# Two-layer decoder: LRU, memory and dilated attention, gated feed-forward

A Trainium2 kernel in raw Bass, and a series of changes to it. Each change is traced through the code, then its result is given.

SP streams 760 weight units through a ring of four `raw` slots; ACT rounds each unit to `w_hi` and DVE writes the remainder to `w_lo`. PE multiplies every unit in three parts (`w_hi` with `a_hi`, `w_hi` with `a_lo`, `w_lo` with `a_hi`) into the two `gemm_ps` accumulators, while `side_ps` serves transposes, gates and attention. ACT and DVE drain each chunk, and activations are kept as high and low halves in `xT`, `mix` and `mid`. In the feed-forward stage ACT puts the Silu of one chunk in `piece[:, 0, :]`, DVE multiplies it with the next chunk into `piece[:, 1, :]`, and the two engines split that into `mid_hi` and `mid_lo`. Engines are ordered only by counting semaphores such as `S.lo_done`, `S.unit_used` and `S.chunk_drained`.

## The inputs

The reference program's inputs, by name, type and shape:

~~~text
x: float32 [1, 256, 2048]
mem: float32 [1, 256, 2048]
mem_norm_g: float32 [2048]
a_pre_mix_g: float32 [1, 2048]
a_post_mix_g: float32 [1, 2048]
a_pre_ffn_g: float32 [1, 2048]
a_post_ffn_g: float32 [1, 2048]
a_w_in: float32 [1, 2048, 3584]
a_conv_w: float32 [1, 4, 1536]
a_conv_b: float32 [1, 1536]
a_gate_a_w: float32 [1, 12, 128, 128]
a_gate_a_b: float32 [1, 1536]
a_gate_x_w: float32 [1, 12, 128, 128]
a_gate_x_b: float32 [1, 1536]
a_lambda: float32 [1, 1536]
a_w_mem_kv: float32 [1, 2048, 1024]
a_w_out: float32 [1, 2048, 2048]
a_w_ffn_in: float32 [1, 2048, 11264]
a_w_ffn_out: float32 [1, 5632, 2048]
kv_norm_g: float32 [2048]
w_kv_shared: float32 [2048, 3072]
b_pre_mix_g: float32 [1, 2048]
b_post_mix_g: float32 [1, 2048]
b_pre_ffn_g: float32 [1, 2048]
b_post_ffn_g: float32 [1, 2048]
b_w_in: float32 [1, 2048, 2048]
b_w_mem_kv: float32 [1, 2048, 1024]
b_w_out: float32 [1, 2048, 2048]
b_w_ffn_in: float32 [1, 2048, 11264]
b_w_ffn_out: float32 [1, 5632, 2048]
~~~

## The kernel

This version passes the check below. Parts that the changes do not touch are left out, as marked.

~~~python
from contextlib import ExitStack
import concourse.bass as bass
import numpy as np
from concourse import mybir
F32 = mybir.dt.float32
F32R = mybir.dt.float32r
ALU = mybir.AluOpType
ACT = mybir.ActivationFunctionType
AX = mybir.AxisListType
P = 128
D = 2048
SEQ = 256
N_MEM = 256
TT = SEQ // P
KT = D // P
HEADS_M = 4
HEADS_D = 12
LRU_BLOCKS = 12
TAPS = 4
D_FF = 5632
FKT = D_FF // P
COLS = 512
FT = COLS // P
UK = 2
UNIT = UK * COLS
RING = 4
CU = KT // UK
FCU = FKT // UK
EPS = 1e-6
SCALE = float(P) ** -0.5
LRU_C = 8.0
DIL = (1, 4, 16)
GROUPS = len(DIL)
PER_GROUP = HEADS_D // GROUPS
FAR = 1e30
MIX_ORDER = [12, 13, 14, 15] + list(range(12))
STAGES = (("memA", 2, CU), ("memB", 2, CU), ("qmA", 1, CU), ("xg", 6, CU), ("outA", 4, CU),
          ("ffn_inA", 22, CU), ("ffn_outA", 4, FCU), ("qmB", 1, CU), ("kv", 6, CU), ("qB", 3, CU),
          ("outB", 4, CU), ("ffn_inB", 22, CU), ("ffn_outB", 4, FCU))
UNIT0, CHUNK0 = {}, {}
_u = _c = 0
for _name, _chunks, _units in STAGES:
    UNIT0[_name], CHUNK0[_name] = _u, _c
    _u += _chunks * _units
    _c += _chunks
N_UNITS = _u
class Sems:
    def __init__(self, sem):
        self.consts_in = sem("consts_in")
        self.gates_in = sem("gates_in")
        self.mem_in = sem("mem_in")
        self.x_in = sem("x_in")
        self.post_g_in = sem("post_g_in")
        self.out_stored = sem("out_stored")
        self.hi_done = sem("hi_done")
        self.lo_done = sem("lo_done")
        self.unit_used = sem("unit_used")
        self.chunk_drained = sem("chunk_drained")
        self.y_scaled = sem("y_scaled")
        self.sq_summed = sem("sq_summed")
        self.var_ready = sem("var_ready")
        self.std_ready = sem("std_ready")
        self.rstd_ready = sem("rstd_ready")
        self.h_new = sem("h_new")
        self.hn_ready = sem("hn_ready")
        self.tp_ready = sem("tp_ready")
        self.t_ready = sem("t_ready")
        self.xhi_ready = sem("xhi_ready")
        self.xT_ready = sem("xT_ready")
        self.pads_zero = sem("pads_zero")
        self.lru_abs = sem("lru_abs")
        self.lru_ez = sem("lru_ez")
        self.lru_c = sem("lru_c")
        self.conv_done = sem("conv_done")
        self.gates_done = sem("gates_done")
        self.gates_drained = sem("gates_drained")
        self.decay_ready = sem("decay_ready")
        self.ratio_ready = sem("ratio_ready")
        self.sqrt_done = sem("sqrt_done")
        self.scan_y = sem("scan_y")
        self.y_hi = sem("y_hi")
        self.y_ready = sem("y_ready")
        self.mid_hi_done = sem("mid_hi_done")
        self.mid_lo_done = sem("mid_lo_done")
        self.att_s = sem("att_s")
        self.att_mx = sem("att_mx")
        self.att_exp = sem("att_exp")
        self.att_p = sem("att_p")
        self.att_pt = sem("att_pt")
        self.att_ptc = sem("att_ptc")
        self.att_o = sem("att_o")
        self.m_hi = sem("m_hi")
        self.m_ready = sem("m_ready")
        self.dil_s = sem("dil_s")
        self.dil_mx = sem("dil_mx")
        self.dil_exp = sem("dil_exp")
        self.dil_p = sem("dil_p")
        self.dil_pt = sem("dil_pt")
        self.dil_ptc = sem("dil_ptc")
        self.dil_o = sem("dil_o")
        self.d_hi = sem("d_hi")
        self.d_ready = sem("d_ready")
        self.dve_step = sem("dve_step")
        self.far_in = sem("far_in")
def units_by(c):
    for name, chunks, units in STAGES:
        if c <= CHUNK0[name] + chunks:
            return UNIT0[name] + units * (c - CHUNK0[name])
NORM_GAINS = (1, 1, 1, 2, 1)
GROUP0 = [4 * n for n in range(5)]
TURN0 = [4 * sum(NORM_GAINS[:n]) for n in range(5)]
def build(nc, stream, x, mem, gains, lru, gate_w, post_g, dist, ident_in, out):
    with ExitStack() as ctx:
        def sb(name, shape, dt=F32):
            return ctx.enter_context(nc.sbuf_tensor(name, shape, dt))
        S = Sems(lambda name: ctx.enter_context(nc.semaphore(name)))
        landed = [ctx.enter_context(nc.semaphore(f"landed{s}")) for s in range(RING)]
        raw = sb("raw", [P, RING, UNIT])
        w_hi = sb("w_hi", [P, RING, UNIT], F32R)
        w_lo = sb("w_lo", [P, RING, UNIT], F32R)
        h = sb("h", [P, TT, D])
        piece = sb("piece", [P, 2, TT * COLS])
        kT_B = sb("kT_B", [P, HEADS_M, N_MEM])
        v_B = sb("v_B", [P, 2, COLS])
        ident = sb("identity", [P, P])
        gain = sb("gain", [P, 6, KT])
        lr = sb("lr", [P, 8, LRU_BLOCKS])
        lc = sb("lc", [P, 8, LRU_BLOCKS])
        st = sb("st", [P, 64])
        x_size, m_size = 2 * KT * SEQ * 4, 2 * FKT * SEQ * 4
        x_at = (nc.sbuf_base + 31) // 32 * 32
        sb("area", [P, (x_size + m_size) // 4])
        m_at = x_at + x_size
        def at(name, shape, offset, dt=F32):
            return nc.alloc_sbuf_tensor_at(name, shape, dt, offset=offset)
# ... lines 136 to 161 left out
        gemm_ps = [ctx.enter_context(nc.psum_tensor(f"gemm_ps{i}", [P, 1024], F32)) for i in range(2)]
        side_ps = [ctx.enter_context(nc.psum_tensor(f"side_ps{i}", [P, 1024], F32)) for i in range(2)]
        block = ctx.enter_context(nc.Block())
        def norm_plan(n):
            to_x, to_m = (xT_hi, xT_lo), (mix_hi, mix_lo)
            return ((yg, ((0, *to_m),)), (h, ((1, *to_x),)), (h, ((2, *to_x),)),
                    (h, ((3, *to_x), (4, *to_m))), (h, ((5, *to_x),)))[n]
        def ssq(n):
            return st[:, 2 * n:2 * n + 2]
        def rstd(n):
            return st[:, 10 + 2 * n:12 + 2 * n]
        def y_ssq(layer_stage):
            return st[:, 32:40]
        def y_rstd():
            return st[:, 40:42]
        mx, nmx, zz, rz = st[:, 44:46], st[:, 46:48], st[:, 48:50], st[:, 50:52]
        @block.sync
        def _(sp):
            for s in range(RING):
                sp.dma_start(raw[:, s, :], stream[s]).then_inc(landed[s], 16)
            with sp.Fori(1, N_UNITS // RING) as i:
                for s in range(RING):
                    sp.wait_ge(S.lo_done, i * RING + (s + 1 - RING))
                    sp.dma_start(raw[:, s, :], stream[bass.ds(i * RING + s, 1)].rearrange("a p n -> (a p) n")
                                 ).then_inc(landed[s], 16)
            for t in range(TT):
                sp.wait_ge(S.h_new, 3 * TT + t + 1)
                sp.dma_start(out[t * P:(t + 1) * P, :], h[:, t, :]).then_inc(S.out_stored, 16)
            sp.wait_ge(S.out_stored, 16 * TT)
        @block.gpsimd
        def _(pool):
            pool.dma_start(ident[:], ident_in).then_inc(S.consts_in, 16)
            pool.dma_start(gain[:].rearrange("p a b -> p (a b)"), gains).then_inc(S.consts_in, 16)
            pool.dma_start(lr[:].rearrange("p a b -> p (a b)"), lru).then_inc(S.consts_in, 16)
            pool.memset(xbp[:, :, 0:TAPS - 1], 0.0).then_inc(S.pads_zero, 1)
            pool.dma_start(gw[:].rearrange("p a b -> p (a b)"), gate_w).then_inc(S.gates_in, 16)
            for n, name in enumerate(("outA", "ffn_outA", "outB", "ffn_outB")):
                pool.wait_ge(S.unit_used, UNIT0["qB" if name == "outB" else name])
                pool.dma_start(pg[:], post_g[n:n + 1, :].to_broadcast([P, D])).then_inc(S.post_g_in, 16)
                if name == "ffn_outA":
                    pool.wait_ge(S.unit_used, UNIT0["qmB"])
                    pool.dma_start(far[:].rearrange("p a b -> p (a b)"), dist).then_inc(S.far_in, 16)
        @block.tensor
        def _(pe):
            def unit(n, slot, feature, acts, kts, first, last, pair):
                a_hi, a_lo = acts
                acc = gemm_ps[pair]
                pe.wait_ge(S.lo_done, n + 1)
                for k, kt in enumerate(kts):
                    tiles = FT if feature else TT
                    for t in range(tiles):
                        w = slice(k * COLS + (t * P if feature else 0), k * COLS + (t * P + P if feature else COLS))
                        for part, (w_part, a_part) in enumerate(((w_hi, a_hi), (w_hi, a_lo), (w_lo, a_hi))):
                            begin = first and k == 0 and part == 0
                            end = last and k == UK - 1 and part == 2
                            if feature:
                                mm = pe.matmul(acc[:, t * SEQ:(t + 1) * SEQ], w_part[:, slot, w], a_part[:, kt, :],
                                               start=begin and t % 2 == 0, stop=end, skip_group_check=True)
                            else:
                                mm = pe.matmul(acc[:, t * COLS:(t + 1) * COLS], a_part[:, kt, t * P:(t + 1) * P],
                                               w_part[:, slot, w], start=begin, stop=end)
                mm.then_inc(S.unit_used, 1)
                return mm
            def chunk(n, c, base, pair, feature, acts, kts, before=None, after=None):
                if not isinstance(c, int) or c >= 2:
                    pe.wait_ge(S.chunk_drained, c - 1)
                units = len(kts) // UK
                for u in range(units):
                    if before:
                        before(u)
                    unit(n + u, (base + u) % RING, feature, acts, kts[UK * u:UK * u + UK], u == 0,
                         u == units - 1, pair)
                    if after and u % RING == RING - 1:
                        after(u // RING)
            def wait_xT(norm, g=0):
                def before(u):
                    if u % 2 == 0:
                        pe.wait_ge(S.xT_ready, TURN0[norm] + NORM_GAINS[norm] * (u // 2) + g + 1)
                return before
            def norm_transposes(n):
                if n == 0:
                    pe.wait_ge(S.consts_in, 48)
                for q in range(4):
                    pe.wait_ge(S.hn_ready, GROUP0[n] + q + 1)
                    if GROUP0[n] + q >= 2:
                        m, qq = (n, q - 2) if q >= 2 else (n - 1, q + 2)
                        pe.wait_ge(S.t_ready, TURN0[m] + NORM_GAINS[m] * (qq + 1))
                    for k in range(4):
                        for t in range(TT):
                            tr = pe.transpose(side_ps[q % 2][:, k * SEQ + t * P:k * SEQ + (t + 1) * P],
                                              piece[:, q % 2, t * COLS + k * P:t * COLS + (k + 1) * P], ident[:])
                    tr.then_inc(S.tp_ready, 1)
            def mem_head(layer, head, step):
                q, kT, v = ((q_A, kT_A, v_A), (q_B, kT_B, v_B))[layer]
                n = HEADS_M * layer + head
                ps = side_ps[0]
                if step == 0:
                    if head == 0:
                        pe.wait_ge(S.chunk_drained, CHUNK0[("qmA", "qmB")[layer]] + 1)
                    if n:
                        pe.wait_ge(S.m_ready, n)
                    for t in range(TT):
                        mm = pe.matmul(ps[:, t * N_MEM:(t + 1) * N_MEM], q[:, head, t * P:(t + 1) * P],
                                       kT[:, head, :], start=True, stop=True)
                    mm.then_inc(S.att_s, 1)
                elif step == 1:
                    pe.wait_ge(S.att_p, n + 1)
                    for k in range(2):
                        for t in range(TT):
                            mm = pe.transpose(ps[:, COLS + k * SEQ + t * P:COLS + k * SEQ + (t + 1) * P],
                                              piece[:, 0, t * N_MEM + k * P:t * N_MEM + (k + 1) * P], ident[:])
                    mm.then_inc(S.att_pt, 1)
                else:
                    pe.wait_ge(S.att_ptc, n + 1)
                    for k in range(2):
                        mm = pe.matmul(ps[:, 0:SEQ], v[:, k, head * P:(head + 1) * P],
                                       piece[:, 1, k * SEQ:(k + 1) * SEQ], start=k == 0, stop=k == 1)
                    mm.then_inc(S.att_o, 1)
            def gates(j, part):
                if part == 0:
                    pe.wait_ge(S.conv_done, j + 1)
                if j + part:
                    pe.wait_ge(S.gates_drained, 2 * j + part)
                for g in range(2):
                    for b in range(2):
                        block_n = FT * j + 2 * part + b
                        mm = pe.matmul(side_ps[1][:, g * COLS + b * SEQ:g * COLS + (b + 1) * SEQ],
                                       gw[:, LRU_BLOCKS * g + block_n, :], xc[:, 2 * part + b, :],
                                       start=True, stop=True)
                mm.then_inc(S.gates_done, 1)
            def dil_scores(i):
                e = i % 2
                if i >= 2:
                    pe.wait_ge(S.d_ready, GROUPS * (i - 1))
                for g in range(GROUPS):
                    head = PER_GROUP * g + i
                    pe.matmul(side_ps[e][:, g * P:(g + 1) * P], q_D[:, head, 0:P], kT_D[:, head, 0:P],
                              start=True, stop=True)
                    mm = pe.matmul(gemm_ps[e][:, g * SEQ:(g + 1) * SEQ], q_D[:, head, P:SEQ], kT_D[:, head, :],
                                   start=True, stop=True)
                mm.then_inc(S.dil_s, 1)
            def dil_pt_ps(e, g):
                return (side_ps[e][:, 512:896], side_ps[e][:, 0:384], gemm_ps[e][:, 0:384])[g]
            def dil_o_ps(e, g):
                return (gemm_ps[e][:, 768:1024], gemm_ps[e][:, 0:256], side_ps[e][:, 0:256])[g]
            def dil_values(i):
                e = i % 2
                pe.wait_ge(S.dil_p, i + 1)
                for g in range(GROUPS):
                    ps = dil_pt_ps(e, g)
                    pe.transpose(ps[:, 0:P], dS[:, e, g * P:(g + 1) * P], ident[:])
                    for k in range(2):
                        mm = pe.transpose(ps[:, (1 + k) * P:(2 + k) * P],
                                          dS[:, e, 384 + g * SEQ + k * P:384 + g * SEQ + (k + 1) * P], ident[:])
                    mm.then_inc(S.dil_pt, 1)
                for g in range(GROUPS):
                    head = PER_GROUP * g + i
                    n = GROUPS * i + g
                    pe.wait_ge(S.dil_ptc, GROUPS * i + (GROUPS if g else 1))
                    o_ps = dil_o_ps(e, g)
                    pe.matmul(o_ps[:, 0:P], v_D[:, 0, head * P:(head + 1) * P], dPT[:, g, 0:P],
                              start=True, stop=True)
                    for k in range(2):
                        mm = pe.matmul(o_ps[:, P:SEQ], v_D[:, k, head * P:(head + 1) * P],
                                       dPT[:, g, (1 + k) * P:(2 + k) * P], start=k == 0, stop=k == 1)
                    mm.then_inc(S.dil_o, 1)
            def pair_of(c):
                return c % 2
# ... lines 330 to 332 left out
            for layer in range(2):
                for c in range(2):
# ... lines 335 to 337 left out
                    chunk(u0, c0, u0, pair_of(c0), c == 0, m_acts, k_all,
                          before=wait_xT(0) if c0 == 0 else None)
            u0, c0 = UNIT0["qmA"], CHUNK0["qmA"]
            chunk(u0, c0, u0, pair_of(c0), True, x_acts, k_all, before=wait_xT(1))
            for c in range(6):
                def after(half, c=c):
                    slot = 2 * c + half
                    mem_head(0, slot // 3, slot % 3)
                    if slot % 4 == 3:
                        if slot // 4 == 0:
                            pe.wait_ge(S.gates_in, 16)
                        gates(slot // 4, 0)
                        if slot == 11:
                            gates(2, 1)
                    elif slot % 4 == 0 and slot:
                        gates(slot // 4 - 1, 1)
                u0, c0 = UNIT0["xg"] + CU * c, CHUNK0["xg"] + c
                chunk(u0, c0, u0, pair_of(c0), True, x_acts, k_all, after=after)
            def wait_mix_A(u):
                if u == 0:
                    pe.wait_ge(S.m_ready, HEADS_M)
                elif u % 2 == 0:
                    pe.wait_ge(S.y_ready, u // 2)
            def wait_mix_B(u):
                if u == 0:
                    pe.wait_ge(S.m_ready, 2 * HEADS_M)
                    pe.wait_ge(S.d_ready, HEADS_D)
            def out_projection(name, waits):
                u0, c0 = UNIT0[name], CHUNK0[name]
                with pe.Fori(0, 2) as i:
                    for c in range(2):
                        chunk(i * (2 * CU) + (u0 + CU * c), i * 2 + (c0 + c), u0, pair_of(c0 + c), False, m_acts,
                              MIX_ORDER, before=waits if c == 0 else None)
            def ffn(layer, norm):
                name = "ffn_in" + layer
                u0, c0 = UNIT0[name], CHUNK0[name]
                with pe.Fori(0, 11) as i:
                    for c in range(2):
                        chunk(i * (2 * CU) + (u0 + CU * c), i * 2 + (c0 + c), u0, pair_of(c0 + c), True, x_acts,
                              k_all, before=wait_xT(norm) if c == 0 else None)
                name = "ffn_out" + layer
                u0, c0 = UNIT0[name], CHUNK0[name]
                first_pair = 11 * "AB".index(layer)
                def wait_mid(u):
                    if u % 2 == 0:
                        pe.wait_ge(S.mid_lo_done, first_pair + u // 2 + 1)
# ... lines 384 to 394 left out
                def after(half, c=c):
                    slot = 2 * c + half
                    mem_head(1, slot // 3, slot % 3)
# ... lines 398 to 415 left out
        def tp(q):
            return side_ps[q % 2][:, :]
        @block.scalar
        def _(act):
            def split(n, slot, first_use=False):
                act.wait_ge(landed[slot], n_landed(n, slot))
                if not first_use:
                    act.wait_ge(S.unit_used, n + (1 - RING))
                act.activation(w_hi[:, slot, :], raw[:, slot, :], ACT.Copy).then_inc(S.hi_done, 1)
            def n_landed(n, slot):
                if isinstance(n, int):
                    return 16 * (n // RING + 1)
                return n * 4 + (16 - 4 * slot)
            def split_range(n0, count):
                turns = count // RING if count > 2 * RING else 0
                if turns:
                    with act.Fori(0, turns) as i:
                        for u in range(RING):
                            split(i * RING + (n0 + u), (n0 + u) % RING)
                for n in range(n0 + turns * RING, n0 + count):
                    split(n, n % RING, n < RING)
# ... lines 437 to 449 left out
            def norm_std(k):
                act.wait_ge(S.var_ready, k + 1)
                act.activation(st[:, 56:58], st[:, 54:56], ACT.Sqrt).then_inc(S.std_ready, 1)
            def norm_rows(n):
                src, targets = norm_plan(n)
                act.wait_ge(S.rstd_ready, n + 1)
                if n:
                    act.wait_ge(S.xT_ready, TURN0[n])
                def rows(q):
                    for t in range(TT):
                        ins = act.activation(piece[:, q % 2, t * COLS:(t + 1) * COLS],
                                             src[:, t, q * COLS:(q + 1) * COLS], ACT.Copy, scale=rstd(n)[:, t:t + 1])
                    ins.then_inc(S.hn_ready, 1)
                def hi(q):
                    for g, (_, hi_to, _) in enumerate(targets):
                        turn = TURN0[n] + len(targets) * q + g
                        act.wait_ge(S.t_ready, turn + 1)
                        act.activation(hi_to[:, 4 * q:4 * q + 4, :].rearrange("p a b -> p (a b)"), piece[:, q % 2, :],
                                       ACT.Copy).then_inc(S.xhi_ready, 1)
                for q in range(4):
                    if q >= 2:
                        act.wait_ge(S.xT_ready, TURN0[n] + len(targets) * (q - 1))
                    rows(q)
                    if q:
                        hi(q - 1)
                hi(3)
            def drain(c, dst):
                act.wait_ge(S.unit_used, units_by(c + 1))
                act.activation(dst, gemm_ps[c % 2][:], ACT.Copy).then_inc(S.chunk_drained, 1)
            def flat(ap):
                return ap.rearrange("p a b -> p (a b)")
            def y_squares(name, c):
                k = {"outA": 0, "ffn_outA": 4, "outB": 8, "ffn_outB": 12}[name] + c
                act.wait_ge(S.y_scaled, k + 1)
                act.wait_ge(S.sq_summed, {"outA": 2, "ffn_outA": 3, "outB": 4, "ffn_outB": 5}[name] * TT)
                act.wait_ge(S.chunk_drained, CHUNK0[name] + c)
                for t in range(TT):
                    ins = act.activation(scrap[:, t * COLS:(t + 1) * COLS], gemm_ps[(CHUNK0[name] + c) % 2][:, t * COLS:(t + 1) * COLS],
                                         ACT.Square, accum_out=y_ssq(name)[:, 2 * c + t:2 * c + t + 1])
                ins.then_inc(S.chunk_drained, 1)
            def mem_softmax(layer, head):
                n = HEADS_M * layer + head
                act.wait_ge(S.att_mx, n + 1)
                for t in range(TT):
                    ins = act.activation(piece[:, 0, t * N_MEM:(t + 1) * N_MEM],
                                         side_ps[0][:, t * N_MEM:(t + 1) * N_MEM], ACT.Exp,
                                         bias=nmx[:, t:t + 1], scale=SCALE, accum_out=zz[:, t:t + 1])
                ins.then_inc(S.att_exp, 1)
            def mem_react(layer, slot):
                head, stp = slot // 3, slot % 3
                n = HEADS_M * layer + head
                if stp == 0:
                    mem_softmax(layer, head)
                elif stp == 1:
                    act.wait_ge(S.att_pt, n + 1)
                    act.activation(piece[:, 1, 0:COLS], side_ps[0][:, COLS:2 * COLS], ACT.Copy).then_inc(S.att_ptc, 1)
                else:
                    act.wait_ge(S.att_o, n + 1)
                    act.activation(mix_hi[:, 12 + head, :], side_ps[0][:, 0:SEQ], ACT.Copy).then_inc(S.m_hi, 1)
            def gate_sigmoids(j, part):
                act.wait_ge(S.gates_done, 2 * j + part + 1)
                if part == 0 and j:
                    act.wait_ge(S.y_ready, j)
                for g, dst in enumerate((rr, ii)):
                    for b in range(2):
                        k = 2 * part + b
                        ins = act.activation(dst[:, k, :], side_ps[1][:, g * COLS + b * SEQ:g * COLS + (b + 1) * SEQ],
                                             ACT.Sigmoid, bias=lr[:, 5 + g, FT * j + k:FT * j + k + 1])
                ins.then_inc(S.gates_drained, 1)
            def lru_act(j):
                act.wait_ge(S.gates_drained, 2 * j + 2)
                if j == 0:
                    act.wait_ge(S.lru_c, 1)
                for b in range(FT):
                    k = FT * j + b
                    act.activation(bb[:, b, :], rr[:, b, :], ACT.Tanh, scale=lc[:, 1, k:k + 1])
                    act.activation(aa[:, b, :], rr[:, b, :], ACT.Exp, scale=lc[:, 0, k:k + 1]).then_inc(S.decay_ready, 1)
                act.wait_ge(S.ratio_ready, j + 1)
                act.activation(flat(rr[:]), flat(bb[:]), ACT.Sqrt, scale=2.0).then_inc(S.sqrt_done, 1)
                act.wait_ge(S.scan_y, j + 1)
                act.activation(flat(mix_hi[:, FT * j:FT * j + FT, :]), flat(ii[:]), ACT.Copy).then_inc(S.y_hi, 1)
            def copy_xb(j, c):
                act.wait_ge(S.unit_used, units_by(c + 1))
                if j:
                    act.wait_ge(S.conv_done, j)
                act.activation(xbp[:, :, TAPS - 1:], gemm_ps[c % 2][:].rearrange("p (a b) -> p a b", a=FT), ACT.Copy
                               ).then_inc(S.chunk_drained, 1)
            def gelu(j, c):
                act.wait_ge(S.unit_used, units_by(c + 1))
                act.activation(flat(ge[:]), gemm_ps[c % 2][:], ACT.Gelu_apprx_tanh).then_inc(S.chunk_drained, 1)
            for t in range(TT):
                act.dma_start(yg[:, t, :], mem[t * P:(t + 1) * P, :]).then_inc(S.mem_in, 16)
            for t in range(TT):
                act.dma_start(h[:, t, :], x[t * P:(t + 1) * P, :]).then_inc(S.x_in, 16)
            norm_squares(0)
            norm_squares(1)
            norm_std(0)
            norm_rows(0)
            act.wait_ge(S.lru_abs, 1)
            act.activation(lc[:, 2, :], lc[:, 2, :], ACT.Exp, scale=-1.0).then_inc(S.lru_ez, 1)
            norm_std(1)
            mem_dst = (flat(kT_A[:]), flat(v_A[:]), flat(kT_B[:]), flat(v_B[:]))
# ... lines 552 to 581 left out
            def token_stage(name, units):
                for c in range(1, 4):
                    n0 = UNIT0[name] + units * c
                    split_range(n0, 4)
                    y_squares(name, c - 1)
                    split_range(n0 + 4, units - 4)
            def post_norm(name, k, norm, next_unit):
                split_range(next_unit, 4)
                y_squares(name, 3)
                norm_std(k)
                norm_squares(norm)
                norm_std(k + 1)
                norm_rows(norm)
            def mid_hi_part(c, at_tile):
                act.wait_ge(S.chunk_drained, c)
                act.activation(flat(mid_hi[:, at_tile, :]), piece[:, 1, :], ACT.Copy).then_inc(S.mid_hi_done, 1)
            def ffn_in(layer):
                name = "ffn_in" + layer
                u0, c0 = UNIT0[name], CHUNK0[name]
                def one(i, peeled):
                    if not peeled:
                        for u in range(4):
                            split(i * 16 + (u0 + u), u)
                        mid_hi_part(i * 2 + c0, bass.ds(i * FT - FT, FT))
                    for u in range(4, 8):
                        split(i * 16 + (u0 + u), u % RING)
                    for u in range(8, 12):
                        split(i * 16 + (u0 + u), u % RING)
                    act.wait_ge(S.unit_used, i * 16 + (u0 + CU))
                    act.activation(piece[:, 0, :], gemm_ps[c0 % 2][:], ACT.Silu).then_inc(S.chunk_drained, 1)
                    for u in range(12, 16):
                        split(i * 16 + (u0 + u), u % RING)
# ... lines 614 to 644 left out
            def dil_pt_ps(e, g):
                return (side_ps[e][:, 512:896], side_ps[e][:, 0:384], gemm_ps[e][:, 0:384])[g]
            def dil_o_ps(e, g):
                return (gemm_ps[e][:, 768:1024], gemm_ps[e][:, 0:256], side_ps[e][:, 0:256])[g]
            def dil_exp(i):
                e = i % 2
                act.wait_ge(S.dil_mx, i + 1)
                for t, cols in enumerate((slice(0, 384), slice(384, 1152))):
                    ins = act.activation(dS[:, e, cols], dS[:, e, cols], ACT.Exp, bias=nmx[:, t:t + 1], scale=SCALE,
                                         accum_out=zz[:, t:t + 1])
                ins.then_inc(S.dil_exp, 1)
# ... lines 656 to 676 left out
        def _(dve):
            steps = [0]
            def step(ins):
                steps[0] += 1
                ins.then_inc(S.dve_step, 1)
                dve.wait_ge(S.dve_step, steps[0])
            def flat(ap):
                return ap.rearrange("p a b -> p (a b)")
            def split(n, slot):
                dve.wait_ge(S.hi_done, n + 1)
                dve.tensor_tensor(w_lo[:, slot, :], raw[:, slot, :], w_hi[:, slot, :].bitcast(F32), ALU.subtract
                                  ).then_inc(S.lo_done, 1)
            def split_range(n0, count):
                turns = count // RING if count > 2 * RING else 0
                if turns:
                    with dve.Fori(0, turns) as i:
                        for u in range(RING):
                            split(i * RING + (n0 + u), (n0 + u) % RING)
                for n in range(n0 + turns * RING, n0 + count):
                    split(n, n % RING)
            def lo_part(dst, whole, hi):
                return dve.tensor_tensor(dst, whole, hi, ALU.subtract)
            def variance(src):
                dve.tensor_scalar(st[:, 54:56], src, 1.0 / D, EPS, ALU.mult, ALU.add).then_inc(S.var_ready, 1)
            def norm_var(n):
                dve.wait_ge(S.sq_summed, TT * (n + 1))
                variance(ssq(n))
            def norm_rstd(n, k):
                dve.wait_ge(S.std_ready, k + 1)
                dve.reciprocal(rstd(n), st[:, 56:58]).then_inc(S.rstd_ready, 1)
# ... lines 707 to 721 left out
            def y_scale(name, c):
                k = ("outA", "ffn_outA", "outB", "ffn_outB").index(name)
                cc = CHUNK0[name] + c
                dve.wait_ge(S.unit_used, units_by(cc + 1))
                dve.wait_ge(S.post_g_in, 16 * (k + 1))
                dve.tensor_tensor(yg[:, :, c * COLS:(c + 1) * COLS], gemm_ps[cc % 2][:].rearrange("p (t n) -> p t n", t=TT),
                                  pg[:, c * COLS:(c + 1) * COLS].unsqueeze(1).to_broadcast([P, TT, COLS]), ALU.mult
                                  ).then_inc(S.y_scaled, 1)
            def residual(name, k):
                dve.wait_ge(S.chunk_drained, CHUNK0[name] + 4)
                step(dve.tensor_reduce(st[:, 42:44], y_ssq(name).rearrange("p (c t) -> p t c", t=TT), AX.X, ALU.add))
                variance(st[:, 42:44])
                dve.wait_ge(S.std_ready, k + 1)
                step(dve.reciprocal(y_rstd(), st[:, 56:58]))
                for t in range(TT):
                    dve.scalar_tensor_tensor(h[:, t, :], yg[:, t, :], y_rstd()[:, t:t + 1], h[:, t, :], ALU.mult,
                                             ALU.add).then_inc(S.h_new, 1)
            def mem_react(layer, slot):
                head, stp = slot // 3, slot % 3
                n = HEADS_M * layer + head
                if stp == 0:
                    dve.wait_ge(S.att_s, n + 1)
                    step(dve.tensor_reduce(mx, side_ps[0][:, 0:COLS].rearrange("p (t n) -> p t n", t=TT), AX.X, ALU.max))
                    dve.tensor_scalar(nmx, mx, -SCALE, None, ALU.mult).then_inc(S.att_mx, 1)
                    dve.wait_ge(S.att_exp, n + 1)
                    step(dve.reciprocal(rz, zz))
                    for t in range(TT):
                        p = piece[:, 0, t * N_MEM:(t + 1) * N_MEM]
                        ins = dve.tensor_scalar(p, p, rz[:, t:t + 1], None, ALU.mult)
                    ins.then_inc(S.att_p, 1)
                elif stp == 2:
                    dve.wait_ge(S.m_hi, n + 1)
                    lo_part(mix_lo[:, 12 + head, :], side_ps[0][:, 0:SEQ], mix_hi[:, 12 + head, :].bitcast(F32)
                            ).then_inc(S.m_ready, 1)
# ... lines 756 to 771 left out
            def lru(j):
# ... lines 773 to 782 left out
                step(ins)
                dve.wait_ge(S.chunk_drained, CHUNK0["xg"] + 2 * j + 2)
                dve.tensor_tensor(flat(ii[:]), flat(rr[:]), flat(ge[:]), ALU.mult).then_inc(S.scan_y, 1)
                dve.wait_ge(S.y_hi, j + 1)
                lo_part(flat(mix_lo[:, FT * j:FT * j + FT, :]), flat(ii[:]),
                        flat(mix_hi[:, FT * j:FT * j + FT, :]).bitcast(F32)).then_inc(S.y_ready, 1)
            def decay_constants():
                lam, z, s, s2, acc, t = (lr[:, 7, :], lc[:, 2, :], lc[:, 3, :], lc[:, 4, :], lc[:, 5, :], lc[:, 6, :])
                dve.wait_ge(S.lru_ez, 1)
                step(dve.tensor_scalar(t, z, 2.0, None, ALU.add))
                step(dve.reciprocal(t, t))
# ... lines 794 to 803 left out
                step(dve.tensor_scalar(lc[:, 0, :], t, -LRU_C, None, ALU.mult))
                dve.tensor_scalar(lc[:, 1, :], t, LRU_C, None, ALU.mult).then_inc(S.lru_c, 1)
            dve.wait_ge(S.consts_in, 48)
            norm_var(0)
            norm_rstd(0, 0)
            lam = lr[:, 7, :]
            step(dve.tensor_scalar(lc[:, 7, :], lam, -1.0, None, ALU.mult))
            dve.tensor_tensor(lc[:, 2, :], lc[:, 7, :], lam, ALU.max).then_inc(S.lru_abs, 1)
            norm_turn(0)
            norm_var(1)
# ... lines 814 to 832 left out
            def token_stage(name, units):
                for c in range(1, 4):
                    n0 = UNIT0[name] + units * c
                    split_range(n0, 4)
                    y_scale(name, c - 1)
                    split_range(n0 + 4, units - 4)
            def post_norm(name, k, norm, next_unit):
                split_range(next_unit, 4)
                y_scale(name, 3)
                residual(name, k)
                norm_var(norm)
                norm_rstd(norm, k + 1)
                norm_turn(norm)
            def ffn_in(layer):
                name = "ffn_in" + layer
                u0, c0 = UNIT0[name], CHUNK0[name]
                k0 = 11 * "AB".index(layer)
                def hidden(k, c, u, at_tile):
                    dve.wait_ge(S.chunk_drained, c - 1)
                    dve.wait_ge(S.unit_used, u)
                    if not isinstance(k, int) or k > 1:
                        dve.wait_ge(S.mid_lo_done, k - 1)
                    dve.tensor_tensor(piece[:, 1, :], piece[:, 0, :], gemm_ps[(c0 + 1) % 2][:], ALU.mult
                                      ).then_inc(S.chunk_drained, 1)
                    dve.wait_ge(S.mid_hi_done, k)
                    lo_part(flat(mid_lo[:, at_tile, :]), piece[:, 1, :], flat(mid_hi[:, at_tile, :]).bitcast(F32)
                            ).then_inc(S.mid_lo_done, 1)
                def one(i, peeled):
                    if not peeled:
                        for u in range(4):
                            split(i * 16 + (u0 + u), u)
                        hidden(i + k0, i * 2 + c0, i * 16 + u0,
                               slice(0, FT) if isinstance(i, int) else bass.ds(i * FT - FT, FT))
                    for u in range(4, 16):
                        split(i * 16 + (u0 + u), u % RING)
                one(0, True)
                one(1, False)
                with dve.Fori(2, 11) as i:
                    one(i, False)
                n0 = UNIT0["ffn_out" + layer]
                split_range(n0, 4)
                hidden(k0 + 11, c0 + 22, n0, slice(FKT - FT, FKT))
                split_range(n0 + 4, FCU - 4)
            token_stage("outA", CU)
            post_norm("outA", 2, 2, UNIT0["ffn_inA"])
            ffn_in("A")
            token_stage("ffn_outA", FCU)
            post_norm("ffn_outA", 4, 3, UNIT0["qmB"])
            split_range(UNIT0["qmB"] + 4, 10 * CU)
            for slot in range(12):
                mem_react(1, slot)
            def dil_o_ps(e, g):
                return (gemm_ps[e][:, 768:1024], gemm_ps[e][:, 0:256], side_ps[e][:, 0:256])[g]
            def dil_scores(i):
                e = i % 2
                dve.wait_ge(S.dil_s, i + 1)
                if i == 0:
                    dve.wait_ge(S.far_in, 16)
                if i >= 2:
                    dve.wait_ge(S.dil_pt, GROUPS * (i - 1))
                for g in range(GROUPS):
                    slope = -(2.0 ** (-8.0 * (PER_GROUP * g + i + 1) / HEADS_D)) / SCALE
                    dve.scalar_tensor_tensor(dS[:, e, g * P:(g + 1) * P], far[:, g, P:2 * P], slope,
                                             side_ps[e][:, g * P:(g + 1) * P], ALU.mult, ALU.add)
                    ins = dve.scalar_tensor_tensor(dS[:, e, 384 + g * SEQ:384 + (g + 1) * SEQ], far[:, g, :], slope,
                                                   gemm_ps[e][:, g * SEQ:(g + 1) * SEQ], ALU.mult, ALU.add)
                step(ins)
                dve.tensor_reduce(mx[:, 0:1], dS[:, e, 0:384], AX.X, ALU.max)
                step(dve.tensor_reduce(mx[:, 1:2], dS[:, e, 384:1152], AX.X, ALU.max))
                dve.tensor_scalar(nmx, mx, -SCALE, None, ALU.mult).then_inc(S.dil_mx, 1)
            def dil_norm(i):
                e = i % 2
                dve.wait_ge(S.dil_exp, i + 1)
                step(dve.reciprocal(rz, zz))
                for t, cols in enumerate((slice(0, 384), slice(384, 1152))):
                    ins = dve.tensor_scalar(dS[:, e, cols], dS[:, e, cols], rz[:, t:t + 1], None, ALU.mult)
                ins.then_inc(S.dil_p, 1)
            dil_scores(0)
            dil_norm(0)
            for i in range(PER_GROUP):
# ... lines 913 to 916 left out
                for g in range(GROUPS):
                    head = PER_GROUP * g + i
                    dve.wait_ge(S.d_hi, GROUPS * i + g + 1)
                    lo_part(mix_lo[:, head, :], dil_o_ps(e, g), mix_hi[:, head, :].bitcast(F32)).then_inc(S.d_ready, 1)
            split_range(UNIT0["outB"] + 4, 4)
            token_stage("outB", CU)
# ... lines 923 to 927 left out
def tiles(w, k_order, cols):
    out = []
    for c in cols:
        block = w[:, c:c + COLS].reshape(-1, P, COLS)[k_order]
        block = block.reshape(-1, UK, P, COLS).transpose(0, 2, 1, 3)
        out.append(block.reshape(-1, P, UNIT))
    return out
def by_partition(v):
    return v.reshape(-1, P).T
def kernel(**inputs):
# ... lines 938 to 970 left out
    args = [nc.dram_tensor(k, v.shape, mybir.dt.from_np(v.dtype), kind="ExternalInput").ap() for k, v in arrays.items()]
    args.append(nc.dram_tensor("out", (SEQ, D), F32, kind="ExternalOutput").ap())
# ... lines 973 to 976 left out
~~~

## The check

Each version is built for the chip and then run in the instruction-level simulator with its race detector on. The run must end, and the outputs must be finite and agree with the reference within bounds. A version can fail by a data race (a PSUM bank conflict among them), a semaphore race, a deadlock, NaN or inf, wrong values, a read of memory that it has not written, or a refusal by the build. The simulator fills memory that was never written with NaN and refuses most reads of bytes that still belong to an earlier tile.

## Change 1, to the kernel above

~~~diff
--- before.py
+++ after.py
@@ -1,4 +1,5 @@
 from contextlib import ExitStack
+from types import SimpleNamespace
 import concourse.bass as bass
 import numpy as np
 from concourse import mybir
@@ -850,8 +851,7 @@
                 def hidden(k, c, u, at_tile):
                     dve.wait_ge(S.chunk_drained, c - 1)
                     dve.wait_ge(S.unit_used, u)
-                    if not isinstance(k, int) or k > 1:
-                        dve.wait_ge(S.mid_lo_done, k - 1)
+                    dve.wait_ge(S.mid_lo_done, k - 1)
                     dve.tensor_tensor(piece[:, 1, :], piece[:, 0, :], gemm_ps[(c0 + 1) % 2][:], ALU.mult
                                       ).then_inc(S.chunk_drained, 1)
                     dve.wait_ge(S.mid_hi_done, k)
@@ -861,8 +861,7 @@
                     if not peeled:
                         for u in range(4):
                             split(i * 16 + (u0 + u), u)
-                        hidden(i + k0, i * 2 + c0, i * 16 + u0,
-                               slice(0, FT) if isinstance(i, int) else bass.ds(i * FT - FT, FT))
+                        hidden(i + k0, i * 2 + c0, i * 16 + u0, bass.ds(i * FT - FT, FT))
                     for u in range(4, 16):
                         split(i * 16 + (u0 + u), u % RING)
                 one(0, True)
~~~

In `hidden`, the wait on `S.mid_lo_done` at `k - 1` becomes unconditional, every call in `one` passes `bass.ds(i * FT - FT, FT)`, and an import of `SimpleNamespace` is added. Two things are to be checked: whether `bass.ds` with the plain integer `i` of `one(1, False)` selects the first `FT` tiles of `mid_hi` and `mid_lo`, and whether the wait at `k = 1` is accepted and satisfied.

`FT` is `COLS // P`, which is 4. `one(0, True)` skips `hidden`, so the only integer turn that reaches it is `one(1, False)`, where `bass.ds(i * FT - FT, FT)` is a start of 0 and a size of 4. `bass.ds` takes a start and a size, as `bass.ds(i * RING + s, 1)` does for one unit of `stream`. The tiles are therefore 0 to 3, the same as `slice(0, FT)`, for both `mid_hi` and `mid_lo`. The loop from 2 covers tiles 4 to 39, and the last call keeps `slice(FKT - FT, FKT)`, tiles 40 to 43.

In layer A `k0` is 0, so the new wait at `k = 1` asks for `S.mid_lo_done` to be at least 0. A greater-or-equal test against 0 holds with no increment. Later calls wait for 1 to 10, and each earlier `lo_part` has added one. In layer B `k` starts at 12 and waits for 11, which layer A's 1 + 9 + 1 calls supply. `SimpleNamespace` is imported but never used, so both places hold.

Verdict: it passes the check.

Result: the version passed the check.

## Change 2, on top of change 1

~~~diff
--- before.py
+++ after.py
@@ -45,64 +45,6 @@
     _u += _chunks * _units
     _c += _chunks
 N_UNITS = _u
-class Sems:
-    def __init__(self, sem):
-        self.consts_in = sem("consts_in")
-        self.gates_in = sem("gates_in")
-        self.mem_in = sem("mem_in")
-        self.x_in = sem("x_in")
-        self.post_g_in = sem("post_g_in")
-        self.out_stored = sem("out_stored")
-        self.hi_done = sem("hi_done")
-        self.lo_done = sem("lo_done")
-        self.unit_used = sem("unit_used")
-        self.chunk_drained = sem("chunk_drained")
-        self.y_scaled = sem("y_scaled")
-        self.sq_summed = sem("sq_summed")
-        self.var_ready = sem("var_ready")
-        self.std_ready = sem("std_ready")
-        self.rstd_ready = sem("rstd_ready")
-        self.h_new = sem("h_new")
-        self.hn_ready = sem("hn_ready")
-        self.tp_ready = sem("tp_ready")
-        self.t_ready = sem("t_ready")
-        self.xhi_ready = sem("xhi_ready")
-        self.xT_ready = sem("xT_ready")
-        self.pads_zero = sem("pads_zero")
-        self.lru_abs = sem("lru_abs")
-        self.lru_ez = sem("lru_ez")
-        self.lru_c = sem("lru_c")
-        self.conv_done = sem("conv_done")
-        self.gates_done = sem("gates_done")
-        self.gates_drained = sem("gates_drained")
-        self.decay_ready = sem("decay_ready")
-        self.ratio_ready = sem("ratio_ready")
-        self.sqrt_done = sem("sqrt_done")
-        self.scan_y = sem("scan_y")
-        self.y_hi = sem("y_hi")
-        self.y_ready = sem("y_ready")
-        self.mid_hi_done = sem("mid_hi_done")
-        self.mid_lo_done = sem("mid_lo_done")
-        self.att_s = sem("att_s")
-        self.att_mx = sem("att_mx")
-        self.att_exp = sem("att_exp")
-        self.att_p = sem("att_p")
-        self.att_pt = sem("att_pt")
-        self.att_ptc = sem("att_ptc")
-        self.att_o = sem("att_o")
-        self.m_hi = sem("m_hi")
-        self.m_ready = sem("m_ready")
-        self.dil_s = sem("dil_s")
-        self.dil_mx = sem("dil_mx")
-        self.dil_exp = sem("dil_exp")
-        self.dil_p = sem("dil_p")
-        self.dil_pt = sem("dil_pt")
-        self.dil_ptc = sem("dil_ptc")
-        self.dil_o = sem("dil_o")
-        self.d_hi = sem("d_hi")
-        self.d_ready = sem("d_ready")
-        self.dve_step = sem("dve_step")
-        self.far_in = sem("far_in")
 def units_by(c):
     for name, chunks, units in STAGES:
         if c <= CHUNK0[name] + chunks:
@@ -114,7 +56,13 @@
     with ExitStack() as ctx:
         def sb(name, shape, dt=F32):
             return ctx.enter_context(nc.sbuf_tensor(name, shape, dt))
-        S = Sems(lambda name: ctx.enter_context(nc.semaphore(name)))
+        S = SimpleNamespace(**{name: ctx.enter_context(nc.semaphore(name)) for name in ("consts_in gates_in mem_in x_in post_g_in out_stored hi_done lo_done unit_used "
+                     "chunk_drained y_scaled sq_summed var_ready std_ready rstd_ready h_new hn_ready "
+                     "tp_ready t_ready xhi_ready xT_ready pads_zero lru_abs lru_ez lru_c conv_done gates_done "
+                     "gates_drained decay_ready tanh_done ratio_ready sqrt_done scan_y y_hi y_ready "
+                     "mid_hi_done mid_lo_done att_s att_mx att_exp att_p att_pt "
+                     "att_ptc att_o m_hi m_ready dil_s dil_mx dil_exp dil_p dil_pt dil_ptc dil_o d_hi "
+                     "d_ready dve_step far_in").split()})
         landed = [ctx.enter_context(nc.semaphore(f"landed{s}")) for s in range(RING)]
         raw = sb("raw", [P, RING, UNIT])
         w_hi = sb("w_hi", [P, RING, UNIT], F32R)
@@ -523,7 +471,7 @@
                     act.wait_ge(S.lru_c, 1)
                 for b in range(FT):
                     k = FT * j + b
-                    act.activation(bb[:, b, :], rr[:, b, :], ACT.Tanh, scale=lc[:, 1, k:k + 1])
+                    act.activation(bb[:, b, :], rr[:, b, :], ACT.Tanh, scale=lc[:, 1, k:k + 1]).then_inc(S.tanh_done, 1)
                     act.activation(aa[:, b, :], rr[:, b, :], ACT.Exp, scale=lc[:, 0, k:k + 1]).then_inc(S.decay_ready, 1)
                 act.wait_ge(S.ratio_ready, j + 1)
                 act.activation(flat(rr[:]), flat(bb[:]), ACT.Sqrt, scale=2.0).then_inc(S.sqrt_done, 1)
@@ -851,7 +799,6 @@
                 def hidden(k, c, u, at_tile):
                     dve.wait_ge(S.chunk_drained, c - 1)
                     dve.wait_ge(S.unit_used, u)
-                    dve.wait_ge(S.mid_lo_done, k - 1)
                     dve.tensor_tensor(piece[:, 1, :], piece[:, 0, :], gemm_ps[(c0 + 1) % 2][:], ALU.mult
                                       ).then_inc(S.chunk_drained, 1)
                     dve.wait_ge(S.mid_hi_done, k)
@@ -865,8 +812,7 @@
                     for u in range(4, 16):
                         split(i * 16 + (u0 + u), u % RING)
                 one(0, True)
-                one(1, False)
-                with dve.Fori(2, 11) as i:
+                with dve.Fori(1, 11) as i:
                     one(i, False)
                 n0 = UNIT0["ffn_out" + layer]
                 split_range(n0, 4)
@@ -881,7 +827,7 @@
             for slot in range(12):
                 mem_react(1, slot)
             def dil_o_ps(e, g):
-                return (gemm_ps[e][:, 768:1024], gemm_ps[e][:, 0:256], side_ps[e][:, 0:256])[g]
+                return (gemm_ps[e][:, 768:1024], gemm_ps[e][:, 512:768], side_ps[e][:, 0:256])[g]
             def dil_scores(i):
                 e = i % 2
                 dve.wait_ge(S.dil_s, i + 1)
~~~

The semaphores move into a `SimpleNamespace` with an added `tanh_done`, `hidden` loses its wait on `S.mid_lo_done`, the DVE loop starts at 1, and DVE's `dil_o_ps` names `512:768` for group 1. Two things are to be checked: whether `hidden` overwrites `piece[:, 1, :]` only after its earlier readers finish, and whether DVE's `dil_o_ps` names the columns that PE writes and ACT reads.

`piece[:, 1, :]` has two readers after each product: ACT in `mid_hi_part`, which increments `S.mid_hi_done`, and DVE's own `lo_part`. Every `hidden` executes `dve.wait_ge(S.mid_hi_done, k)` before that `lo_part`, so ACT's read is complete before DVE can reach the next overwrite. DVE's queue is strict FIFO by the Trainium skill's PSUM page, and 16 splits stand between `lo_part` and the next product. That product also waits on `S.unit_used`, whose units needed 12 of those splits finished. The dropped wait leaves this place ordered.

PE's `dil_o_ps(e, 1)` is `gemm_ps[e][:, 0:256]`, and ACT's function names the same columns, so `mix_hi` for heads 4 to 7 receives the attention output. DVE's function now returns `gemm_ps[e][:, 512:768]`. PE's `dil_scores` writes those columns with group 2's raw scores, and neither `dil_pt_ps` nor PE's `dil_o_ps` overwrites them.

`lo_part` therefore stores scores minus `mix_hi` in `mix_lo`. The `w_hi` with `a_lo` product adds this to the projection, so four of the twelve heads contribute scores in place of attention output.

Verdict: it gives wrong values.

Result: the version gave wrong values.

~~~text
output 0 (1, 256, 2048): relative error 7.391e-01 (under 2e-2 is asked for); farthest at (0, 206, 832): -4.909968376159668 for 3.197620391845703
~~~

## Change 3, to the kernel above

This one passes the check and is taken as given; a later change starts from it.

~~~diff
--- before.py
+++ after.py
@@ -866,8 +866,7 @@
                     for u in range(4, 16):
                         split(i * 16 + (u0 + u), u % RING)
                 one(0, True)
-                one(1, False)
-                with dve.Fori(2, 11) as i:
+                with dve.Fori(1, 11) as i:
                     one(i, False)
                 n0 = UNIT0["ffn_out" + layer]
                 split_range(n0, 4)
~~~

## Change 4, on top of change 3

This one passes the check and is taken as given; later changes start from it.

~~~diff
--- before.py
+++ after.py
@@ -1,4 +1,5 @@
 from contextlib import ExitStack
+from types import SimpleNamespace
 import concourse.bass as bass
 import numpy as np
 from concourse import mybir
@@ -44,64 +45,6 @@
     _u += _chunks * _units
     _c += _chunks
 N_UNITS = _u
-class Sems:
-    def __init__(self, sem):
-        self.consts_in = sem("consts_in")
-        self.gates_in = sem("gates_in")
-        self.mem_in = sem("mem_in")
-        self.x_in = sem("x_in")
-        self.post_g_in = sem("post_g_in")
-        self.out_stored = sem("out_stored")
-        self.hi_done = sem("hi_done")
-        self.lo_done = sem("lo_done")
-        self.unit_used = sem("unit_used")
-        self.chunk_drained = sem("chunk_drained")
-        self.y_scaled = sem("y_scaled")
-        self.sq_summed = sem("sq_summed")
-        self.var_ready = sem("var_ready")
-        self.std_ready = sem("std_ready")
-        self.rstd_ready = sem("rstd_ready")
-        self.h_new = sem("h_new")
-        self.hn_ready = sem("hn_ready")
-        self.tp_ready = sem("tp_ready")
-        self.t_ready = sem("t_ready")
-        self.xhi_ready = sem("xhi_ready")
-        self.xT_ready = sem("xT_ready")
-        self.pads_zero = sem("pads_zero")
-        self.lru_abs = sem("lru_abs")
-        self.lru_ez = sem("lru_ez")
-        self.lru_c = sem("lru_c")
-        self.conv_done = sem("conv_done")
-        self.gates_done = sem("gates_done")
-        self.gates_drained = sem("gates_drained")
-        self.decay_ready = sem("decay_ready")
-        self.ratio_ready = sem("ratio_ready")
-        self.sqrt_done = sem("sqrt_done")
-        self.scan_y = sem("scan_y")
-        self.y_hi = sem("y_hi")
-        self.y_ready = sem("y_ready")
-        self.mid_hi_done = sem("mid_hi_done")
-        self.mid_lo_done = sem("mid_lo_done")
-        self.att_s = sem("att_s")
-        self.att_mx = sem("att_mx")
-        self.att_exp = sem("att_exp")
-        self.att_p = sem("att_p")
-        self.att_pt = sem("att_pt")
-        self.att_ptc = sem("att_ptc")
-        self.att_o = sem("att_o")
-        self.m_hi = sem("m_hi")
-        self.m_ready = sem("m_ready")
-        self.dil_s = sem("dil_s")
-        self.dil_mx = sem("dil_mx")
-        self.dil_exp = sem("dil_exp")
-        self.dil_p = sem("dil_p")
-        self.dil_pt = sem("dil_pt")
-        self.dil_ptc = sem("dil_ptc")
-        self.dil_o = sem("dil_o")
-        self.d_hi = sem("d_hi")
-        self.d_ready = sem("d_ready")
-        self.dve_step = sem("dve_step")
-        self.far_in = sem("far_in")
 def units_by(c):
     for name, chunks, units in STAGES:
         if c <= CHUNK0[name] + chunks:
@@ -113,7 +56,13 @@
     with ExitStack() as ctx:
         def sb(name, shape, dt=F32):
             return ctx.enter_context(nc.sbuf_tensor(name, shape, dt))
-        S = Sems(lambda name: ctx.enter_context(nc.semaphore(name)))
+        S = SimpleNamespace(**{name: ctx.enter_context(nc.semaphore(name)) for name in ("consts_in gates_in mem_in x_in post_g_in out_stored hi_done lo_done unit_used "
+                     "chunk_drained y_scaled sq_summed var_ready std_ready rstd_ready h_new hn_ready "
+                     "tp_ready t_ready xhi_ready xT_ready pads_zero lru_abs lru_ez lru_c conv_done gates_done "
+                     "gates_drained decay_ready tanh_done ratio_ready sqrt_done scan_y y_hi y_ready "
+                     "mid_hi_done mid_lo_done att_s att_mx att_exp att_p att_pt "
+                     "att_ptc att_o m_hi m_ready dil_s dil_mx dil_exp dil_p dil_pt dil_ptc dil_o d_hi "
+                     "d_ready dve_step far_in").split()})
         landed = [ctx.enter_context(nc.semaphore(f"landed{s}")) for s in range(RING)]
         raw = sb("raw", [P, RING, UNIT])
         w_hi = sb("w_hi", [P, RING, UNIT], F32R)
@@ -522,7 +471,7 @@
                     act.wait_ge(S.lru_c, 1)
                 for b in range(FT):
                     k = FT * j + b
-                    act.activation(bb[:, b, :], rr[:, b, :], ACT.Tanh, scale=lc[:, 1, k:k + 1])
+                    act.activation(bb[:, b, :], rr[:, b, :], ACT.Tanh, scale=lc[:, 1, k:k + 1]).then_inc(S.tanh_done, 1)
                     act.activation(aa[:, b, :], rr[:, b, :], ACT.Exp, scale=lc[:, 0, k:k + 1]).then_inc(S.decay_ready, 1)
                 act.wait_ge(S.ratio_ready, j + 1)
                 act.activation(flat(rr[:]), flat(bb[:]), ACT.Sqrt, scale=2.0).then_inc(S.sqrt_done, 1)
@@ -861,8 +810,7 @@
                     if not peeled:
                         for u in range(4):
                             split(i * 16 + (u0 + u), u)
-                        hidden(i + k0, i * 2 + c0, i * 16 + u0,
-                               slice(0, FT) if isinstance(i, int) else bass.ds(i * FT - FT, FT))
+                        hidden(i + k0, i * 2 + c0, i * 16 + u0, bass.ds(i * FT - FT, FT))
                     for u in range(4, 16):
                         split(i * 16 + (u0 + u), u % RING)
                 one(0, True)
~~~

## Change 5, on top of change 4

~~~diff
--- before.py
+++ after.py
@@ -165,7 +165,8 @@
                             end = last and k == UK - 1 and part == 2
                             if feature:
                                 mm = pe.matmul(acc[:, t * SEQ:(t + 1) * SEQ], w_part[:, slot, w], a_part[:, kt, :],
-                                               start=begin and t % 2 == 0, stop=end, skip_group_check=True)
+                                               start=begin and t % 2 == 0, stop=end and t % 2 == 1,
+                                               skip_group_check=True)
                             else:
                                 mm = pe.matmul(acc[:, t * COLS:(t + 1) * COLS], a_part[:, kt, t * P:(t + 1) * P],
                                                w_part[:, slot, w], start=begin, stop=end)
@@ -799,8 +800,7 @@
                 def hidden(k, c, u, at_tile):
                     dve.wait_ge(S.chunk_drained, c - 1)
                     dve.wait_ge(S.unit_used, u)
-                    if not isinstance(k, int) or k > 1:
-                        dve.wait_ge(S.mid_lo_done, k - 1)
+                    dve.wait_ge(S.mid_lo_done, k - 1)
                     dve.tensor_tensor(piece[:, 1, :], piece[:, 0, :], gemm_ps[(c0 + 1) % 2][:], ALU.mult
                                       ).then_inc(S.chunk_drained, 1)
                     dve.wait_ge(S.mid_hi_done, k)
~~~

Feature matmuls in `unit` now set `stop` only for odd `t`, and `hidden` waits on `S.mid_lo_done` for `k - 1` at every call. Two things are to be checked: whether the even-`t` columns of `acc` hold complete, readable sums when `gemm_ps` is drained, and whether `S.mid_lo_done` has reached `k - 1` by each call of `hidden`.

Each tile `t` of a feature chunk covers 256 columns of `acc`, so tiles 0 and 1 share one 512-column bank and tiles 2 and 3 the other. `start` on the even tile clears that bank's written bits. The odd tile then finds its bits clear and overwrites, and all later matmuls add. The Trainium skill's PSUM page says that the last-matmul flag has no observable effect, so an even tile without `stop` accumulates the same sums. The flags carry no ordering either: `mm.then_inc(S.unit_used, 1)` sits on the unit's final matmul, tile 3, and matmuls complete in program order. ACT's `drain` waits for `units_by(c + 1)`, by which count the even tiles are complete. The next feature chunk's even-tile `start` clears the bits again.

`hidden` gets a loop value from `dve.Fori(1, 11)` or the integer `k0 + 11`. In layer A the waits run from 0 to 9 and then 10; in layer B from 11 to 20 and then 21. Each earlier call has added one through its `lo_part`, eleven per layer, so the count stands at `k - 1` every time.

Verdict: it passes the check.

Result: the version passed the check.

## Change 6, on top of change 4

~~~diff
--- before.py
+++ after.py
@@ -252,7 +252,7 @@
             def dil_pt_ps(e, g):
                 return (side_ps[e][:, 512:896], side_ps[e][:, 0:384], gemm_ps[e][:, 0:384])[g]
             def dil_o_ps(e, g):
-                return (gemm_ps[e][:, 768:1024], gemm_ps[e][:, 0:256], side_ps[e][:, 0:256])[g]
+                return (gemm_ps[e][:, 768:1024], gemm_ps[e][:, 512:768], side_ps[e][:, 0:256])[g]
             def dil_values(i):
                 e = i % 2
                 pe.wait_ge(S.dil_p, i + 1)
@@ -799,8 +799,7 @@
                 def hidden(k, c, u, at_tile):
                     dve.wait_ge(S.chunk_drained, c - 1)
                     dve.wait_ge(S.unit_used, u)
-                    if not isinstance(k, int) or k > 1:
-                        dve.wait_ge(S.mid_lo_done, k - 1)
+                    dve.wait_ge(S.mid_lo_done, k - 1)
                     dve.tensor_tensor(piece[:, 1, :], piece[:, 0, :], gemm_ps[(c0 + 1) % 2][:], ALU.mult
                                       ).then_inc(S.chunk_drained, 1)
                     dve.wait_ge(S.mid_hi_done, k)
~~~

PE's `dil_o_ps` places group 1 at `gemm_ps[e][:, 512:768]` in place of `0:256`, and `hidden` waits on `S.mid_lo_done` for `k - 1` at every call. Two things are to be checked: whether the `dil_o_ps` of PE, ACT and DVE name the same columns for group 1, and whether `S.mid_lo_done` has reached `k - 1` by each call of `hidden`.

PE's `dil_o_ps(e, 1)` is `gemm_ps[e][:, 512:768]`, while the functions of ACT and DVE still return `gemm_ps[e][:, 0:256]`. Those columns hold PE's transposes for `dil_pt_ps(e, 2)`, so heads 4 to 7 would be read from the wrong place. That fault needs group 1's copy, and group 0's copy comes earlier.

`S.mid_lo_done` holds: `hidden` waits for 0 to 10 in layer A and 11 to 21 in layer B, and each earlier `lo_part` adds one.

What decides is the bank. A bank is 512 fp32 columns, so group 0 at `768:1024` and group 1 at `512:768` share the second bank of `gemm_ps[e]`. In `dil_values(0)` PE raises `S.dil_o` to 1 after group 0, which lets ACT read `768:1024`. PE's only wait between that increment and group 1's matmuls is on `S.dil_ptc` at 3, the count for the transposes in `dPT`. `S.d_hi`, which counts group 0's read, is not waited for there, and the waits on `S.d_ready`, in `dil_scores` from `i = 2` and in `wait_mix_B`, ask for counts that need group 1's output first. PE writes that bank with nothing ordering it against ACT's read; disjoint columns still collide on the chip.

Verdict: it fails with a data race.

Result: the version failed with a data race.

~~~text
PsumBankConflict: PSUM bank conflict (core 0): Activation READ(gemm_ps0) and the earlier PE WRITE(gemm_ps0) both use PSUM bank 1, partitions 0-31, and nothing orders them: the earlier instruction is PE instruction #9459 and engine Activation is only synchronized with PE instructions through #9456. Two engines may not access one 2048-byte PSUM bank within the same 32-partition quadrant at the same time, reads included and whether or not their bytes overlap (here partitions 0-127 on PE and 0-127 on Activation): the bank is one single-ported RAM per partition and the hardware does not arbitrate. On trn2 the NEFF runs to completion and NRT reports TRAINIUM_NC_ERROR_TYPE_PSUM_COLLISION (NRT_EXEC_COMPLETED_WITH_ERR, code 1004), a colliding read can return corrupted data and a colliding Activation or DVE write is mostly dropped; measured for every pairing of a PE write, an Activation read or write and a DVE read or write in one block, clean across quadrants and across banks. Order the two with a semaphore wait, or put them on different banks. (neuron-cc's scheduler fences such pairs, in a pass concourse does not run; Tile serializes the accesses to each PSUM bank.)
[cut]
~~~
